# A change to a kernel

A Trainium2 kernel in raw Bass. Each change is traced through the code before it is run; then its result is given, and at the end why.

## The inputs

From the reference program:

~~~python
D_MODEL = 1024
BATCH = 1
SEQ = 256
DEPTH = 1
DEC_BATCH = 8
DEC_SEQ = 4
PAST_LEN = 2048
PAGE_SIZE = 128
N_META = 16
EPS = 1e-6
NEG_INF = -1e30
A_HEADS = 8
A_KV_HEADS = 2
A_HEAD_DIM = 64
A_GROUP = A_HEADS // A_KV_HEADS
WINDOW = 128
ATTN_BLOCK = 128
ROPE_THETA = 500000.0
ROPE_DIM = A_HEAD_DIM // 4
META_PAD = ATTN_BLOCK - N_META
B_HEADS = 4
B_KEY_DIM = 64
B_VAL_DIM = 128
GATE_RANK = 16
GATE_NORMALIZER = 16.0
GLA_CHUNK = 64
PEER_HEADS = 8
PEER_KEYS = 128
PEER_EXPERTS = PEER_KEYS * PEER_KEYS
PEER_QDIM = 128
PEER_HALF = PEER_QDIM // 2
PEER_TOPK = 16
PEER_BLOCK = 256
A_Q_WIDTH = A_HEADS * A_HEAD_DIM
A_KV_WIDTH = A_KV_HEADS * A_HEAD_DIM
B_QK_WIDTH = B_HEADS * B_KEY_DIM
B_V_WIDTH = B_HEADS * B_VAL_DIM
PROJ_SIZES = (A_Q_WIDTH, A_KV_WIDTH, A_KV_WIDTH, B_QK_WIDTH, B_QK_WIDTH, B_V_WIDTH, B_V_WIDTH, GATE_RANK, D_MODEL, D_MODEL)
PROJ_COLS = sum(PROJ_SIZES)
kernel_name = 'hybrid_swa_gla_peer_step'
_drawn_inputs = setup_inputs
def setup_inputs(seed: int = 0) -> dict:
    key = jax.random.key(seed)
    ks = jax.random.split(key, 21)
    def nrm(k, shape, scale):
        return jax.random.normal(k, shape, jnp.float32) * scale
    return {
        'x_prompt': nrm(ks[0], (BATCH, SEQ, D_MODEL), 1.0),
        'x_sample': nrm(ks[1], (DEC_BATCH, DEC_SEQ, D_MODEL), 1.0),
        'cache_k_window': nrm(ks[2], (DEPTH, DEC_BATCH, WINDOW, A_KV_HEADS, A_HEAD_DIM), 1.0),
        'cache_v_window': nrm(ks[3], (DEPTH, DEC_BATCH, WINDOW, A_KV_HEADS, A_HEAD_DIM), 1.0),
        'state_gla': nrm(ks[4], (DEPTH, DEC_BATCH, B_HEADS, B_KEY_DIM, B_VAL_DIM), 0.5),
        'meta_tokens': nrm(ks[5], (N_META, D_MODEL), 1.0),
        'g_norm_mix': 1.0 + nrm(ks[6], (DEPTH, D_MODEL), 0.05),
        'w_in': nrm(ks[7], (DEPTH, D_MODEL, PROJ_COLS), D_MODEL ** -0.5),
        'w_gate_up': nrm(ks[8], (DEPTH, GATE_RANK, B_QK_WIDTH), GATE_RANK ** -0.5),
        'b_gate': nrm(ks[9], (DEPTH, B_QK_WIDTH), 0.1),
        'attn_sinks': nrm(ks[10], (DEPTH, A_HEADS), 0.5),
        'g_gla_norm': 1.0 + nrm(ks[11], (DEPTH, B_VAL_DIM), 0.05),
        'w_branch_a': nrm(ks[12], (DEPTH, A_Q_WIDTH, D_MODEL), A_Q_WIDTH ** -0.5),
        'w_branch_b': nrm(ks[13], (DEPTH, B_V_WIDTH, D_MODEL), B_V_WIDTH ** -0.5),
        'w_out': nrm(ks[14], (DEPTH, D_MODEL, D_MODEL), D_MODEL ** -0.5),
        'g_norm_ffn': 1.0 + nrm(ks[15], (DEPTH, D_MODEL), 0.05),
        'w_peer_q': nrm(ks[16], (DEPTH, D_MODEL, PEER_HEADS * PEER_QDIM), D_MODEL ** -0.5),
        'peer_sub_keys': nrm(ks[17], (DEPTH, PEER_HEADS, 2, PEER_KEYS, PEER_HALF), PEER_HALF ** -0.5),
        'peer_u': nrm(ks[18], (DEPTH, PEER_EXPERTS, D_MODEL), D_MODEL ** -0.5),
        'peer_v': nrm(ks[19], (DEPTH, PEER_EXPERTS, D_MODEL), PEER_HEADS ** -0.5),
        'g_norm_final': 1.0 + nrm(ks[20], (D_MODEL,), 0.05),
    }
def setup_inputs(seed=0):
    import zlib
    import numpy as np
    out = dict(_drawn_inputs(seed))
    spreads = {}
    factors = {'attn_sinks': 8.0}
    for name, (base, spread) in spreads.items():
        noise = np.random.default_rng([zlib.crc32(name.encode()), seed]).standard_normal(out[name].shape)
        drawn = base * np.exp(spread * noise) if base else spread * noise
        out[name] = __import__('jax').numpy.asarray(drawn.astype(out[name].dtype))
    for name, factor in factors.items():
        out[name] = (out[name] * factor).astype(out[name].dtype)
    return out
~~~

## The kernel

This version passes the check below. Parts that the changes do not touch are left out, as marked.

~~~python
from contextlib import ExitStack
import numpy as np
import concourse.bass as bass
from concourse import mybir
F32 = mybir.dt.float32
F32R = mybir.dt.float32r
I32 = mybir.dt.int32
U32 = mybir.dt.uint32
ALU = mybir.AluOpType
ACT = mybir.ActivationFunctionType
AX_X = mybir.AxisListType.X
P = 128
D = 1024
KT = D // P
SEQ, META, DEC_B, DEC_T = 256, 16, 8, 4
SAMP = DEC_B * DEC_T
PAST, META_PAD, WINDOW = 2048, 112, 128
AH, AKV, AD = 8, 2, 64
AG = AH // AKV
ROPE = AD // 4
THETA = 500000.0
BH, BK, BV = 4, 64, 128
CHUNK = 64
RANK = 16
PH, PK, TOPK = 8, 128, 16
# ... lines 26 to 30 left out
A, B, C = 0, 1, 2
# ... lines 32 to 34 left out
NT = 304
NO = 288
AB = 256
# ... lines 38 to 49 left out
def shape_constants():
# ... lines 51 to 88 left out
    half = 8 * np.arange(8)[:, None] + np.arange(P)[None] // 16
    e8 = (q[:, :, None] % 64 == half).reshape(P, -1).astype(np.float32)
    return np.concatenate([c[k] for k in CST] + [e8], 1)
SECOND_GATES = (4, 5, 6, 7, 0, 1, 2, 3)
def psum_jobs():
    jobs = [("gvecT", "v")]
# ... lines 95 to 106 left out
    jobs += [("spT0", "v"), ("spT1", "v"), ("ga2", "a"), ("spv0", "v"), ("spv1", "v"), ("soT0", "v"), ("soT1", "v"),
             ("ga3", "a")]
# ... lines 109 to 119 stand in the diff
DRAINS = {k: [n for n, e in JOBS if e == k] for k in "vax"}
ORDINAL = {n: i + 1 for e in "vax" for i, n in enumerate(DRAINS[e])}
# ... lines 122 to 130 left out
TILE_OF = (C, A, A, A, A, B, B, B, B)
NQ = N_UNITS * GROUPS
SUM_BANK = {C: 4, A: 6, B: 4}
# ... lines 134 to 145 left out
SHARED = [(8, 1)[q // GROUPS] if q < 2 * GROUPS else 2 for q in range(NQ)]
SPREADS = [q for q in range(NQ) if q % GROUPS % SHARED[q] == 0]
# ... lines 148 to 157 stand in the diff
    return n + 1 if n == 0 else n + 2
FINALS = [(C, (0,)), (A, (0, 1, 2, 3)), (B, (0, 1)), (B, (2, 3))]
FULL_AT = [GROUPS, 5 * GROUPS, NQ - 16, NQ]
def route_at(n):
    return 40 + 16 * (n - 2)
# ... lines 163 to 176 stand in the diff
for _n in range(2, N_UNITS):
    if _n > 2:
# ... lines 179 to 182 left out
WORK.sort(key=lambda w: w[2])
WORK_AT = {w[0]: i for i, w in enumerate(WORK)}
WORK_DRAINS = {e: [w[0] for w in WORK if w[1] == e] for e in "va"}
# ... lines 186 to 192 stand in the diff
PIECES = {w[0]: pieces_of(w[0], w[2]) for w in WORK}
def pieces_from(q):
# ... lines 195 to 197 left out
def hybrid_step(nc, x_prompt, x_sample, cache_k, cache_v, state_gla, meta_tokens, g_mix, w_in, w_gate_up, b_gate,
                sinks, g_gla, w_a, w_b, w_out, g_ffn, w_pq, sub_keys, peer_uv, g_final, cst_in,
                y_prompt, y_sample, nk_prompt, nv_prompt, ns_prompt, nk_sample, nv_sample, ns_sample):
    with ExitStack() as ctx:
        def row_bytes(shape):
            return -(-4 * int(np.prod(shape[1:])) // 32) * 32
        def place(at, *tensors):
            found = []
            for name, shape, *dt in tensors:
                found.append(nc.alloc_sbuf_tensor_at(name, shape, *(dt or [F32]), offset=at))
                at += row_bytes(shape)
            assert at <= SB_END, (tensors[-1], at)
            return found, at
        def sem(name):
            return ctx.enter_context(nc.semaphore(name))
        ps = ctx.enter_context(nc.psum_tensor("ps", [P, 8, 512], F32))
        (cst, x, hT, gvec, gT, stat, xqc, gq, gfq, cstat, fst, keys), at = place(
            SB_BASE, ("cst", [P, CST_COLS]), ("x", [P, 2, D]), ("hT", [P, KT, NT]), ("gvec", [19, P]), ("gT", [P, 19]),
            ("stat", [P, 4, 4]), ("xqc", [P, 256]), ("gq", [P, 256]), ("gfq", [P, 256]),
            ("cstat", [P, 4]), ("fst", [P, 3, 4, 4]), ("keys", [P, PH, P]))
        (junk,), _ = place(at - 4096, ("junk", [P, 4, 256]))
        e8raw = junk[:, :, :].rearrange("p a b -> p (a b)")
        yat_at = at
        (yaT, ybT, mT, ring), room_at = place(at, ("yaT", [P, AG, NO]), ("ybT", [P, BH, NO]), ("mT", [P, KT, AB]),
                                              ("ring", [P, RING, 4096]))
# ... lines 223 to 225 left out
        (hrow, xc), _ = place(l_end, ("hrow", [P, 3, D]), ("xc", [P, D]))
        (kcT, vc, kt, ket, qs, so, pss), h_at = place(
            g_at, ("kcT", [P, DEC_B, P]), ("vc", [P, DEC_B, P]), ("kt", [P, 2, NT]), ("ket", [P, 2, NT]),
            ("qs", [P, 2, P]), ("so", [P, 2, P]), ("pss", [P, 2, 160]))
        (qsz,), _ = place(g_at, ("qsz", [P, BH, DEC_B, SAMP]))
# ... lines 231 to 243 stand in the diff
                            ("st", 5120), ("vb", 6144), ("ke", 3072), ("vblk", 4096), ("eb", 2432), ("oss", 192),
                            ("mq", 2432), ("lrT", 1216), ("wgu", 1024)):
            marks[name] = at
            at += shape
        assert at == end, (at, end)
        (kc,), _ = place(marks["st"], ("kc", [P, DEC_B, P]))
# ... lines 250 to 263 stand in the diff
        (qp,), _ = place(marks["vb"] + 4096 + 2048, ("qp", [P, 2, P]))
        (e8, cand, pick, lists, idx, wT), at = place(
            at, ("e8", [P, 8, P], F32R), ("cand", [P, 2, TOPK * TOPK]), ("pick", [P, 2, TOPK, TOPK]),
            ("lists", [P, 4, 8, TOPK]), ("idx", [P, N_UNITS, GROUPS], I32), ("wT", [P, N_UNITS, GROUPS]))
        (wz_all, dots, acts, sv, si, sif, fv, fpos, fij, fijf, eij, rt, wsum), at = place(
            h_at + 16384, ("wz", [P, NS, 32]), ("dots", [P, NS]), ("acts", [P, 2, NS]), ("sv", [P, 2, 2, TOPK]),
            ("si", [P, 2, 2, TOPK], U32), ("sif", [P, 2, TOPK]), ("fv", [P, 2, TOPK]), ("fpos", [P, 2, TOPK], U32),
# ... lines 271 to 277 stand in the diff
        (uv2, uv3), _ = place(t_at[2], ("uv2", [P, 2 * D]), ("uv3", [P, 2 * D]))
        (hlb, uv4), _ = place(ring_at + 32768, ("hlb", [P, 2, D], F32R), ("uv4", [P, 2 * D]))
        (uv5, uv6), _ = place(t_at[0], ("uv5", [P, 2 * D]), ("uv6", [P, 2 * D]))
        (uv7,), _ = place(mt_at, ("uv7", [P, 2 * D]))
        (h2, hla), _ = place(t_at[1], ("h2", [P, 2, D]), ("hla", [P, 2, D], F32R))
        (gffn,), _ = place(yat_at, ("gffn", [P, D]))
# ... lines 284 to 290 left out
        def C_(name):
            at, w = CST_AT[name]
            return cst[:, at:at + w]
        ident = C_("ident")
# ... lines 295 to 300 left out
        quarters_landed, keys_landed, e8_landed, gffn_landed = (sem(k) for k in ("quarters_landed", "keys_landed",
                                                                                "e8_landed", "gffn_landed"))
        mixer_out = sem("mixer_out")
# ... lines 304 to 306 left out
        filled = sem("bank_filled")
# ... lines 308 to 310 left out
        zeroed = sem("zeroed")
# ... lines 312 to 322 left out
        merged, c_merged, decayed = sem("merged"), sem("c_merged"), sem("decayed")
        x2_ready = sem("x2_ready")
# ... lines 325 to 331 stand in the diff
        work_drained = {"v": sem("work_drained_v"), "a": sem("work_drained_a")}
        spread, dotted, gelu_done, factored, wz_ready, combined = (sem(k) for k in (
            "spread", "dotted", "gelu_done", "factored", "wz_ready", "combined"))
        xq_ready, acc_read = sem("xq_ready"), sem("acc_read")
        pool_turn = sem("pool_turn")
        fin_ssq, y_ready = sem("fin_ssq"), sem("y_ready")
        quarter_ssq, scale_ready = sem("quarter_ssq"), sem("scale_ready")
        N_SMALL_IN, N_CACHE_IN, N_MIX_OUT = 2, 4, 8
        def take(eng, job):
            eng.wait_ge(filled, AT[job] + 1)
            return ps[:, AT[job] % 8, :]
        def release(ins, job):
            ins.then_inc(drained[DRAINER[job]], 1)
        def need(eng, *names):
            for name in names:
                eng.wait_ge(drained[DRAINER[name]], ORDINAL[name])
# ... lines 348 to 352 left out
        def work_release(ins, job):
            ins.then_inc(work_drained[WORK[WORK_AT[job]][1]], 1)
        def work_need(eng, job):
            eng.wait_ge(work_drained[WORK[WORK_AT[job]][1]], WORK_ORDINAL[job])
# ... lines 357 to 361 left out
        def unit_dmas(unit):
# ... lines 363 to 374 left out
            at = dict(q=Q0, vb=VB0, gb=GB0, qkb=QB0, ga0=GA0, ga1=GA0 + 512, gr0=GR0, gr1=GR0 + 512)[unit]
            return [(full, w_in_v[:, :, at:at + 512])]
        landed_at, total = {}, [0] * 7
        for name, i, _ in UNITS:
# ... lines 379 to 384 left out
        def _(sp):
            for dst, src in ((gvec[0:8, :], g_mix[0].rearrange("(k p) -> k p", p=P)),
                             (gvec[8:16, :], g_ffn[0].rearrange("(k p) -> k p", p=P)),
                             (gvec[16:18, :], b_gate[0].rearrange("(k p) -> k p", p=P)), (gvec[18:19, :], g_gla)):
                sp.dma_start(dst, src).then_inc(gains_landed, 16)
            sp.dma_start(x[:, A, :], x_prompt[0, 0:128, :]).then_inc(x_in[A], 16)
            sp.dma_start(x[:, B, :], x_prompt[0, 128:256, :]).then_inc(x_in[B], 16)
            sp.dma_start(xc[0:SAMP, :], x_sample.rearrange("b t d -> (b t) d")).then_inc(x_in[C], 16)
            sp.dma_start(xc[SAMP:SAMP + META, :], meta_tokens).then_inc(x_in[C], 16)
# ... lines 394 to 401 stand in the diff
                    sp.wait_ge(mixer_out, 16 * 4)
                for dst, src in unit_dmas(unit):
                    sp.dma_start(dst, src).then_inc(unit_landed[i], 16)
                if unit == "ga0":
                    sp.wait_ge(roped, 3)
                    need(sp, "kv0", "kv1", "kv2")
                    for c0, prompt, sample in ((512, nk_prompt, nk_sample), (640, nv_prompt, nv_sample)):
                        sp.dma_start(prompt[0, 0].rearrange("s g d -> s (g d)"),
                                     qkv[:, B, c0:c0 + P]).then_inc(mixer_out, 16)
                        sp.dma_start(sample[0, :, WINDOW - DEC_T:WINDOW].rearrange("b t g d -> b t (g d)"),
                                     qkv[0:SAMP, C, c0:c0 + P]).then_inc(mixer_out, 16)
                if unit == "gb":
                    for c in range(4):
                        cols, lanes = slice(256 * c, 256 * c + 256), slice(32 * c, 32 * c + 32)
# ... lines 416 to 421 left out
                    sp.dma_start(keys[:, :, :].rearrange("n h (c d) -> n h c d", c=2),
                                 sub_keys[0].rearrange("h c n d -> n h c d")).then_inc(keys_landed, 16)
                if unit == "wq1":
                    sp.wait_ge(states_ready, 4 * 5)
                    for p in range(2):
                        sp.dma_start(ns_prompt[0, 0, 2 * p:2 * p + 2].rearrange("h d e -> (h d) e"),
                                     st[:, 4, p, :]).then_inc(mixer_out, 16)
                    need(sp, "us1.1")
                    for p in range(2):
                        sp.dma_start(ns_sample[0, :, 2 * p:2 * p + 2].rearrange("b h d e -> (h d) b e"),
                                     s0[:, p]).then_inc(mixer_out, 16)
                    sp.wait_ge(filled, AT["kk1"] + 1)
                    sp.dma_start(e8raw, cst_in[:, CST_COLS:CST_COLS + E8_COLS]).then_inc(e8_landed, 16)
            sp.dma_start(gffn[:, :], g_ffn[0:1, :].broadcast_to([P, D])).then_inc(gffn_landed, 16)
            for i, (t, parts) in enumerate(FINALS):
                sp.wait_ge(y_ready, i + 1)
                n, p0 = len(parts), parts[0]
                rows = y_sample.rearrange("b t d -> (b t) d") if t == C else y_prompt[0, 128 * t + 32 * p0:128 * t + 32 * (p0 + n)]
                for c in range(4):
                    cols, lanes = slice(256 * c, 256 * c + 256), slice(32 * c, 32 * c + 32)
                    sp.dma_start(rows[:, cols].rearrange("(q r) e -> r q e", q=n), xq[t][lanes, p0:p0 + n]
                                 ).then_inc(y_out[i], 16)
            sp.wait_ge(mixer_out, 16 * N_MIX_OUT)
            for i in range(len(FINALS)):
                sp.wait_ge(y_out[i], 16 * 4)
            sp.wait_ge(cache_copied, 16 * 2)
        @block.gpsimd
        def _(pool):
# ... lines 450 to 452 left out
            for dst, src in ((wgu[:, :], w_gate_up[0]),
                             (sinkb[:, :], sinks[0:1, :].broadcast_to([P, AH]))):
                pool.dma_start(dst, src).then_inc(small_landed, 16)
            for dst, src in ((kc[:, :, :], cache_k[0].rearrange("b s g d -> s b (g d)")),
# ... lines 457 to 459 left out
                pool.dma_start(dst, src).then_inc(cache_landed, 16)
# ... lines 461 to 464 left out
            for buf in (kz, qh, qs, qzs, pz, atm, ats):
                pool.memset(buf[:], 0.0).then_inc(zeroed, 1)
            pool.wait_ge(zeroed, 7)
            need(pool, "vb2")
            pool.wait_ge(cst_landed, 16)
            pool.wait_ge(filled, AT["spv1"] + 1)
            for m in range(BH):
# ... lines 472 to 478 stand in the diff
            pool.wait_ge(filled, AT["o1"] + 1)
            pool.memset(hlc[:, :].bitcast(F32), 0.0).then_inc(zeroed, 1)
            pool.wait_ge(c_normed, 1)
# ... lines 482 to 489 stand in the diff
                u, s = q // GROUPS, slot_of(q)
# ... lines 491 to 493 left out
                elif q == GROUPS + 16:
                    pool.wait_ge(listed, 3)
# ... lines 496 to 502 stand in the diff
                    pool.wait_ge(work_filled, WORK_AT["wB3"] + 1)
# ... lines 504 to 506 left out
                at = 16 * w + g
# ... lines 508 to 513 left out
        def _(pe):
            def open_(job):
                assert AT[job] == pe_at[0], (job, JOBS[pe_at[0]])
                pe_at[0] += 1
                if AT[job] >= 8:
                    need(pe, JOBS[AT[job] - 8][0])
                return ps[:, AT[job] % 8, :]
            pe_at = [0]
            def close(ins):
                ins.then_inc(filled, 1)
# ... lines 524 to 539 left out
            def turn_normed(t):
                pe.wait_ge(rows_normed, t + 1)
                r = ROWS[t]
                for half in range(2):
                    bank = open_(f"hT{t}.{half}").rearrange("p (k r) -> p k r", k=4)
                    for k in range(4):
                        c0 = (4 * half + k) * P
# ... lines 547 to 605 left out
            def second_gate(mt):
                unit_ready(pe, f"gr{mt // 4}")
                cols_of(f"gr{mt // 4}", f"gr{mt}", (mt % 4) * P, P, AB)
# ... lines 609 to 626 left out
            def branch(out, unit, mt, rows):
                w = slot(unit, 4)
                unit_ready(pe, unit)
                for j in range(4):
                    ins = pe.matmul(out, w[:, j, mt * P:mt * P + P], rows[:, j, 0:AB], start=(j == 0), stop=(j == 3))
                return ins
# ... lines 633 to 731 left out
            for h in range(BH):
                lanes = slice(SAMP * h, SAMP * h + SAMP)
                pe.matmul(bank[lanes, 0:BV], ats[:, h, :], vb[0:SAMP, C, h * BV:h * BV + BV], start=True, stop=False)
            for b in range(DEC_B):
                for h in range(BH):
                    lanes = slice(SAMP * h, SAMP * h + SAMP)
# ... lines 738 to 747 left out
            def sample_update(p):
                pe.wait_ge(decayed, 1)
                pe.wait_ge(vblk_ready, 2 * p + 2)
# ... lines 751 to 758 stand in the diff
                bank = open_(f"o{t}")
                need(pe, f"AT{t}")
# ... lines 761 to 769 left out
            def turn_read(t):
                bank = open_(f"ybT{t}").rearrange("p (j r) -> p j r", j=BH)
                need(pe, f"o{t}")
# ... lines 773 to 789 stand in the diff
            turn_read(A)
# ... lines 791 to 793 left out
            for m in range(2):
# ... lines 795 to 800 stand in the diff
            need(pe, "pqC")
# ... lines 802 to 823 stand in the diff
                for k in range(4):
# ... lines 825 to 833 left out
            def head_queries(bank, n):
                t, h0 = TILE_OF[n], 2 * ((n - 1) % 4)
# ... lines 836 to 841 left out
                for hh in range(2):
                    c0 = (h0 + hh) % 4 * P
# ... lines 844 to 847 left out
            def first_queries(bank, part):
# ... lines 849 to 852 left out
                for k in (2 * part, 2 * part + 1):
                    for hh in range(2):
                        ins = pe.matmul(bank[:, hh * P:hh * P + P], w[:, k, hh * P:hh * P + P],
                                        hT[:, k, COL[A]:COL[A] + P], start=(k == 0 and hh == 0), stop=True,
                                        skip_group_check=True)
                return ins
# ... lines 859 to 871 stand in the diff
                q = SPREADS[k]
                t, g = TILE_OF[q // GROUPS], pick_of(q)[0]
                rows, v = (hlc[:, :], g % 4) if t == C else (hl[t][:, g // 8, :], g % 8)
# ... lines 875 to 889 left out
            def combine(q):
# ... lines 891 to 901 left out
                bank, c0 = SUM_BANK[t] + part // 2, part % 2 * 256
# ... lines 903 to 907 left out
            def out_quarter(out, t, i, part):
# ... lines 909 to 911 left out
                for k in range(4 * part, 4 * part + 4):
                    c0 = i % 2 * 256
# ... lines 914 to 916 left out
            def turn_rows(out, t, half):
                pe.wait_ge(rows_normed, 4 + t)
                bank = out.rearrange("p (k r) -> p k r", k=4)
                for k in range(4):
                    c0 = (4 * half + k) * P
                    ins = pe.transpose(bank[:, k, :], h2[:, t, c0:c0 + P], ident)
                return ins
            def turn_quarter(out, i):
                work_need(pe, f"wA{i}")
                for m in range(2):
                    c0 = 256 * i + m * P
# ... lines 928 to 978 left out
        def _(act):
            def drains(job):
                assert DRAINS["a"][a_at[0]] == job, (job, DRAINS["a"][a_at[0]])
                a_at[0] += 1
                return take(act, job)
            a_at, spare = [0], mT[:, 0:4, 0:256]
            def copy(out, in_, job):
                release(act.activation(out, in_, ACT.Copy), job)
# ... lines 987 to 1043 left out
            def keep_gate(mt):
                copy(mT[:, mt, :], drains(f"ga{mt}")[:, 0:AB], f"ga{mt}")
            def quarter_gate(n, job):
                release(act.activation(sgq[:, n, :], drains(job)[:, 0:256], ACT.Sigmoid), job)
# ... lines 1048 to 1075 left out
            keep_gate(3)
            turn(B)
# ... lines 1078 to 1100 stand in the diff
                rms(oss[:, t, 2, :], oss[:, t, 0, :]).then_inc(o_root, 1)
            act.wait_ge(x2_ready, 1)
            act.activation(sgq[:, 0, :], xqc[:, :], ACT.Square, scale=D ** -0.5, accum_out=cstat[:, 0:1]
                           ).then_inc(c_ssq, 1)
            release(rms(cstat[:, 2:3], drains("sqC")[:, 0:1]), "sqC")
            def keep_second(mt):
                job = f"gr{mt}"
                release(act.activation(sgb[:, mt, :], drains(job)[:, 0:AB], ACT.Sigmoid), job)
            need(act, "ybT1")
            keep_second(SECOND_GATES[0])
# ... lines 1111 to 1117 stand in the diff
                for c in range(4):
                    ins = act.activation(hlc[64 * half:64 * half + 32, 256 * c:256 * c + 256],
                                         part[32 * c:32 * c + 32, :].bitcast(F32), ACT.Copy)
            ins.then_inc(h2_split, 1)
            def list_exp(n):
                act.wait_ge(fv_ready, lists_made(n))
                scale = stat[:, A, 3:4] if TILE_OF[n] == A else 1.0
                act.activation(rt[:, 2:4], rt[:, 2:4], ACT.Exp, scale=scale).then_inc(w_exp, 1)
# ... lines 1126 to 1130 left out
            def high_rows(t):
# ... lines 1132 to 1134 left out
                for half in range(2):
                    act.activation(hl[t][:, half, :], h2[:, t, :], ACT.Copy).then_inc(h2_high, 1)
# ... lines 1137 to 1140 left out
            def quarter_squares(i):
                work_need(act, f"wA{i}")
# ... lines 1143 to 1150 stand in the diff
            def weigh(q):
                u, s = q // GROUPS, q % NS
                g, w = pick_of(q)
                at = 16 * w + g
# ... lines 1155 to 1168 left out
                act.activation(wz[s], C_("slots")[:, 32 * (g % 4):32 * (g % 4) + 32], ACT.Copy,
                               scale=acts[:, 1, s:s + 1]).then_inc(wz_ready, 1)
            def keep_work(job):
# ... lines 1172 to 1176 left out
                if job[0] == "t":
                    for m in range(2):
                        k = 2 * n + m
                        ins = act.activation(hT[:, k, COL[A]:COL[A] + P], bank[:, m * P:m * P + P], ACT.Copy,
                                             scale=gT[:, 8 + k:9 + k])
# ... lines 1182 to 1242 left out
        def _(dve):
# ... lines 1244 to 1248 left out
            def drains(job):
                assert DRAINS["v"][v_at[0]] == job, (job, DRAINS["v"][v_at[0]])
                v_at[0] += 1
                return take(dve, job)
# ... lines 1253 to 1378 left out
            for b in range(DEC_B):
                c0 = (b % 4) * 32
# ... lines 1381 to 1403 left out
            for grp in range(2):
                job = f"spT{grp}"
                bank = drains(job)
                for b in range(4):
                    c0 = b * 32
# ... lines 1409 to 1414 left out
            for grp in range(2):
                job = f"soT{grp}"
                bank = drains(job)
                for g in range(AKV):
                    lanes = slice(g * AD, g * AD + AD)
                    c0 = 256 + grp * 16
                    out = yaT[lanes, :, c0:c0 + 16].rearrange("p j (b t) -> p j b t", t=DEC_T)
                    src = bank[lanes, 0:P].rearrange("p (b h t) -> p h b t", b=4, h=AH)[:, 4 * g:4 * g + 4]
# ... lines 1423 to 1425 left out
            for h in range(BH):
                src = qh[:, h, 256:288].unsqueeze(1).broadcast_to([P, DEC_B, SAMP])
                ins = dve.tensor_tensor(qsz[:, h], src, C_("batch").rearrange("p (b i) -> p b i", b=DEC_B), ALU.mult)
            ins.then_inc(qsz_ready, 1)
            for t in ORDER:
                job, r = f"AT{t}", OUTS[t]
                bank = drains(job)[0:r, 0:BH * r].rearrange("p (h i) -> p h i", h=BH)
# ... lines 1433 to 1435 left out
            last = [288 + META - 1, CHUNK - 1, 2 * CHUNK - 1, 3 * CHUNK - 1, 4 * CHUNK - 1]
            for n in range(5):
# ... lines 1438 to 1441 left out
                for p in range(2):
                    for hh in range(2):
                        lanes = slice(hh * BK, hh * BK + BK)
                        src = bank[lanes, p * 256 + hh * BV:p * 256 + hh * BV + BV]
# ... lines 1446 to 1456 left out
                dve.engine_nop().then_inc(states_ready, 1)
            job = "o2"
            bank = drains(job)
# ... lines 1460 to 1469 stand in the diff
            need(dve, "cga")
            job = "cza"
# ... lines 1472 to 1475 left out
            need(dve, "cgr")
# ... lines 1477 to 1482 stand in the diff
                    job = f"us{p}.{i}"
                    bank = drains(job).rearrange("p (b e) -> p b e", b=4)
                    part = s0[:, p, 4 * i:4 * i + 4, :]
                    release(dve.tensor_tensor(part, part, bank, ALU.add), job)
            def keep_read(t):
# ... lines 1488 to 1491 left out
                rows = yb[:, t, :].rearrange("r (h e) -> r h e", h=BH)
                release(dve.tensor_tensor(rows, bank.rearrange("r (h e) -> r h e", h=BH),
                                          oss[:, t, 3, :].unsqueeze(2).broadcast_to([P, BH, BV]), ALU.mult), job)
            def gate_read(t):
# ... lines 1496 to 1507 stand in the diff
            dve.wait_ge(quarters_landed, 16 * 12)
            release(dve.tensor_tensor(xqc[:, :], xqc[:, :], bank[:, 0:256], ALU.add), job)
            need(dve, job)
            dve.engine_nop().then_inc(x2_ready, 1)
            need(dve, "sqC")
# ... lines 1513 to 1532 stand in the diff
                if side == "a":
                    return dve.tensor_tensor(mT[:, m, :], bank[:, 0:AB], mT[:, m, :], ALU.mult)
                return dve.tensor_tensor(sgb[:, m, :], bank[:, 0:AB], sgb[:, m, :], ALU.mult)
            def merge_end(m):
                dve.tensor_tensor(mT[:, m, :], mT[:, m, :], sgb[:, m, :], ALU.add).then_inc(merged, 1)
# ... lines 1538 to 1652 left out
            def take_list(n, bank):
                dve.tensor_copy(idx[:, n, :], bank[:, 0:32]).then_inc(listed, 1)
                return dve.tensor_copy(wT[:, n, :], bank[:, 32:64])
            need(dve, "psC")
            for step in range(14):
                route_step(0, step)
            ins = take_list(0, drains_list())
            release(ins, "list0")
# ... lines 1661 to 1672 stand in the diff
                return dve.tensor_copy(wT[:, 1, cols], bank[:, 16:32])
            def dot(q):
# ... lines 1675 to 1677 left out
                half = half_of(SPREAD_OF[q])
                rows = ps[:, half:half + 2, :]
                u = uv[slot_of(q)][:, 0:D].rearrange("p (a b) -> p a b", a=2)
                dve.tensor_tensor_reduce(u, rows, u, 1.0, 0.0, ALU.mult, ALU.add, dots[:, s:s + 1]).then_inc(dotted, 1)
            def drain_work(job, q):
# ... lines 1683 to 1688 left out
                elif job[0] == "w":
# ... lines 1690 to 1692 left out
                    if n == 3:
                        work_need(dve, job)
                        dve.engine_nop().then_inc(x2_ready, 1)
                elif job[0] == "l":
# ... lines 1697 to 1701 left out
                    dve.engine_nop().then_inc(weights_listed, 1)
# ... lines 1703 to 1791 left out
~~~

## The check

Each version is built for the chip and then run in the instruction-level simulator with its race detector on. The run must end, and the outputs must be finite and agree with the reference within bounds. A version can fail by a data race, a semaphore race, a deadlock, NaN or inf, wrong values, a read of memory that it has not written, or a refusal by the build. The simulator fills memory that was never written with NaN and refuses most reads of bytes that still belong to an earlier tile.

## Change 1, to the kernel above

~~~diff
--- before.py
+++ after.py
@@ -109,11 +109,11 @@
     jobs += [(f"pTB.{i}", "a") for i in range(4)] + [("ga4", "a"), ("pvB", "a")]
     jobs += [(f"keT{t}", "a") for t in ORDER] + [(f"AT{t}", "v") for t in ORDER] + [("ga5", "a")]
     jobs += [(f"up{n}", "v") for n in range(5)] + [("ga6", "a"), ("ga7", "a"), ("o2", "v"), ("cgr", "a"), ("ybT2", "v")]
-    jobs += [("cza", "v"), ("czb", "v"), ("us0.0", "v"), ("us0.1", "v"), ("o0", "v"), ("mTq", "v"), ("us1.0", "v"),
-             ("us1.1", "v"), ("o1", "v"), ("woC", "v"), ("sqC", "a"), ("ybT0", "v"), ("ybT1", "v"), ("hTC", "v"), ("gr4", "a"), ("pqC", "a"), ("pqTC", "a"),
-             ("kk0", "v"), ("kk1", "v"), ("gr5", "a"), ("psC", "a")]
-    jobs += [(f"gr{m}", "a") for m in SECOND_GATES[2:7]] + [("list0", "x"), (f"gr{SECOND_GATES[7]}", "a"),
-                                                           ("za0", "v"), ("zb0", "v")]
+    jobs += [("cza", "v"), ("czb", "v"), ("o0", "v"), ("mTq", "a"), ("o1", "v"), ("woC", "v"), ("us0.0", "v"),
+             ("us0.1", "v"), ("sqC", "a"), ("ybT0", "v"), ("ybT1", "v"), ("hTC", "v"), (f"gr{SECOND_GATES[0]}", "a"),
+             ("us1.0", "v"), ("us1.1", "v"), ("kk0", "v"), ("kk1", "v"), ("pqC", "a"), ("pqTC", "a"), ("psC", "a")]
+    jobs += [(f"gr{m}", "a") for m in SECOND_GATES[1:6]] + [("list0", "x")]
+    jobs += [(f"gr{m}", "a") for m in SECOND_GATES[6:8]]
     return jobs
 JOBS = psum_jobs()
 AT = {name: i for i, (name, _) in enumerate(JOBS)}
@@ -148,10 +148,10 @@
 SPREAD_OF = [sum(p <= q for p in SPREADS) - 1 for q in range(NQ)]
 HALF_ROUTE = (((0, 1, 2, 3), (4, 5, 6, 7), (8, 9, 10, 11), (12,)),
               ((0, 1), (2, 3), (4, 5, 6), (7, 8, 9), (10, 11), (12,)))
-ROUTE_FROM = (19, 31)
+ROUTE_FROM = (20, 31)
 FIRST_ROUTE = {ROUTE_FROM[w] + i: (w, steps) for w in range(2) for i, steps in enumerate(HALF_ROUTE[w])}
-QUARTER_AT = (13, 15, 16, 17)
-NORM_AT, HIGH_AT, LOW_AT = (23, 56), (24, 66), (26, 74)
+QUARTER_AT = (14, 16, 17, 18)
+NORM_AT, HIGH_AT, LOW_AT = (24, 56), (25, 66), (27, 74)
 def half_of(k):
     return 0 if SPREADS[k] < GROUPS else 2 * ((k + 1) % 2)
 def lists_made(n):
@@ -163,14 +163,14 @@
 def steps_at(n, q):
     return (q - route_at(n),) if 0 <= q - route_at(n) < 14 else ()
 WORK = []
-MERGES = [f"z{_s}{_m}" for _s in "ab" for _m in range(1, KT)]
-MERGE_AT = (-1, -1, 0, 1, 2, 3, 3, 4, 5, 6, 7, 7, 8, 9)
+MERGES = [f"z{_s}{_m}" for _s in "ab" for _m in range(KT)]
+MERGE_AT = (-1, -1, 0, 1, 2, 3, 3, 4, 5, 6, 7, 7, 8, 9, 10, 11)
 for _i, _z in enumerate(MERGES):
     WORK += [(_z, "v", MERGE_AT[_i], MERGE_AT[_i] + (1 if _z == "zb7" else 2), (5, 6, 7, 2)[_i % 4])]
-WORK += [("wA0", "v", 11, 12, 5), ("wA1", "v", 13, 14, 6), ("wA2", "v", 14, 15, 7), ("wA3", "v", 16, 16, 5),
-         ("tA0", "a", 13, 14, 2), ("tA1", "a", 15, 16, 2), ("tA2", "a", 15, 16, 6), ("tA3", "a", 16, 16, 2),
-         ("pq1", "a", 17, 17, 3), ("ps1", "a", 17, 17, 7), ("la1", "v", 22, 22, 2), ("lb1", "v", 36, 36, 5)]
-for _i, (_q, _b) in enumerate(((19, 5), (21, 7), (24, 6), (26, 5))):
+WORK += [("wA0", "v", 12, 13, 5), ("wA1", "v", 14, 15, 6), ("wA2", "v", 15, 16, 7), ("wA3", "v", 17, 17, 5),
+         ("tA0", "a", 14, 15, 2), ("tA1", "a", 16, 17, 2), ("tA2", "a", 16, 17, 6), ("tA3", "a", 17, 17, 2),
+         ("pq1", "a", 18, 18, 3), ("ps1", "a", 18, 18, 7), ("la1", "v", 23, 23, 2), ("lb1", "v", 36, 36, 5)]
+for _i, (_q, _b) in enumerate(((20, 5), (22, 7), (25, 6), (27, 5))):
     WORK += [(f"wB{_i}", "v", _q, _q + (1 if _i == 1 else 2), _b)]
 WORK += [("hB0", "a", 57, 57, 5), ("hB1", "a", 58, 58, 4), ("pq2", "a", 33, 34, 5), ("ps2", "a", 37, 38, 5),
          ("fq0", "a", 36, 37, 4)]
@@ -186,7 +186,7 @@
 WORK_ORDINAL = {n: i + 1 for e in "va" for i, n in enumerate(WORK_DRAINS[e])}
 def pieces_of(job, last):
     if job == "pq1":
-        return 14, 16, 17, 17
+        return 15, 17, 18, 18
     if job in ("wA0", "wA2"):
         return last, last
     return (last - 1, last) if job[0] == "w" else (last,)
@@ -231,13 +231,12 @@
         (qzs, pz, pnT, qh, atm), at = place(
             h_at, ("qzs", [P, DEC_B, P]), ("pz", [P, 2, 4 * P]), ("pnT", [SAMP, 2, P]), ("qh", [P, BH, NT]),
             ("atm", [P, 2, BH, P]))
-        (osq,), _ = place(h_at, ("osq", [P, 2 * BH, BV]))
         (ropet,), _ = place(h_at - 1280, ("ropet", [P, 10, 2 * ROPE]))
         (ats, kTs, sinkb, sinkr, sinkt, soft, softs, gate, yb, ybq, s0, st, vb, ke, vblk, eb, oss, _, lrT, wgu), end = place(
             at, ("ats", [SAMP, BH, SAMP]), ("kTs", [P, SAMP]), ("sinkb", [P, AH]), ("sinkr", [P, 1]),
             ("sinkt", [P, AH]), ("soft", [P, 6, AH]), ("softs", [P, 6, 2]), ("gate", [P, BH, NO]), ("yb", [P, 2, 512]),
             ("ybq", [P, BV]), ("s0", [P, 2, DEC_B, BV]), ("st", [P, 5, 2, BV]), ("vb", [P, 3, 512]),
-            ("ke", [P, 3, 2, P]), ("vblk", [SAMP, DEC_B, BV]), ("eb", [P, 2, NT]), ("oss", [P, 3, 4, BH]),
+            ("ke", [P, 3, 2, P]), ("vblk", [P, DEC_B, BV]), ("eb", [P, 2, NT]), ("oss", [P, 3, 4, BH]),
             ("spent", [P, 2, NT]), ("lrT", [RANK, NT]), ("wgu", [RANK, 256]))
         marks = {}
         for name, shape in (("ats", 512), ("small", 128 + 32 * 3 + 192 + 64), ("gate", 4608), ("yb", 4608), ("s0", 8192),
@@ -250,14 +249,15 @@
         (bcum,), _ = place(marks["mq"], ("bcum", [P, 2, NT]))
         (mq, mTc), _ = place(marks["mq"], ("mq", [P, 256]), ("mTc", [P, KT, SAMP]))
         (sgq,), _ = place(marks["lrT"], ("sgq", [P, 2, 256]))
-        (vblk1,), _ = place(h_at + 4096, ("vblk1", [SAMP, DEC_B, BV]))
-        vblks = (vblk, vblk1)
+        vblks = (vblk[0:SAMP], vblk[64:64 + SAMP])
         vbT = sm[:, 0:5, :].rearrange("p h k -> p (h k)")[:, 0:BH * NT].rearrange("p (h n) -> p h n", h=BH)
         xrow = (x[:, 0, :], x[:, 1, :], xc[:, :])
         t_at = [room_at, l_end, g_at, h_at]
         (sgb,), _ = place(marks["gate"], ("sgb", [P, KT, AB]))
-        (kbd, sc), at = place(marks["s0"], ("kbd", [P, PH, 2 * PK]), ("sc", [P, 2, 2, 2 * PK]))
-        assert at <= marks["vb"]
+        (sc,), at = place(marks["s0"], ("sc", [P, 2, 2, 2 * PK]))
+        assert at <= marks["st"]
+        (keysT,), at = place(marks["st"], ("keysT", [P, PH, PK]))
+        assert at <= marks["st"] + 4096
         (hlc, hiq, loq, qpc, pqc), at = place(
             marks["vb"], ("hlc", [P, D], F32R), ("hiq", [P, 256], F32R), ("loq", [P, 256], F32R),
             ("qpc", [P, 2, P]), ("pqc", [P, 256]))
@@ -271,7 +271,8 @@
             ("fij", [P, 2, TOPK], U32), ("fijf", [P, 2, TOPK]), ("eij", [P, 2, TOPK]), ("rt", [P, 4, TOPK]),
             ("wsum", [P, 2, 2]))
         assert at <= marks["gate"], (at, marks["gate"])
-        (htc, h2q), _ = place(marks["eb"] - 1024, ("htc", [P, KT, SAMP]), ("h2q", [P, 256]))
+        (htc,), _ = place(marks["mq"], ("htc", [P, KT, SAMP]))
+        (h2q,), _ = place(marks["eb"], ("h2q", [P, 256]))
         tslots = [nc.alloc_sbuf_tensor_at(f"tslot{i}", [P, 4096], F32, offset=t) for i, t in enumerate(t_at)]
         wz = [wz_all[:, s, :] for s in range(NS)]
         (uv0, uv1), _ = place(ring_at + 16384, ("uv0", [P, 2 * D]), ("uv1", [P, 2 * D]))
@@ -325,7 +326,7 @@
         c_ssq, c_normed, c_high, c_low = (sem(k) for k in ("c_ssq", "c_normed", "c_high", "c_low"))
         h2_high, h2_split = sem("h2_high"), sem("h2_split")
         e8_ready = sem("e8_ready")
-        kbd_ready = sem("kbd_ready")
+        keys_turned = sem("keys_turned")
         fv_ready, w_exp, routed = sem("fv_ready"), sem("w_exp"), sem("routed")
         listed, weights_listed = sem("listed"), sem("weights_listed")
         work_filled = sem("work_filled")
@@ -394,8 +395,6 @@
             for unit, i, last in UNITS:
                 if last in WORK_AT:
                     sp.wait_ge(work_filled, WORK_AT[last] + 1)
-                elif last == "o1":
-                    need(sp, "o1")
                 elif last:
                     sp.wait_ge(filled, AT[last] + 1)
                 if unit == "wa":
@@ -472,7 +471,7 @@
                 if m == 2:
                     pool.wait_ge(filled, AT["us0.1"] + 1)
                 src = vb[0:SAMP, C, m * BV:m * BV + BV].unsqueeze(1).broadcast_to([SAMP, DEC_B, BV])
-                pool.tensor_tensor(vblks[m % 2][:, :, :], src,
+                pool.tensor_tensor(vblks[m % 2], src,
                                    C_("batch_rows")[0:SAMP].unsqueeze(2).broadcast_to([SAMP, DEC_B, BV]), ALU.mult
                                    ).then_inc(vblk_ready, 1)
             pool.wait_ge(vblk_ready, BH)
@@ -482,8 +481,6 @@
             pool.tensor_copy(hiq[:, :], h2q[:, :]).then_inc(c_high, 1)
             pool.wait_ge(c_high, 1)
             pool.tensor_tensor(loq[:, :], h2q[:, :], hiq[:, :].bitcast(F32), ALU.subtract).then_inc(c_low, 1)
-            pool.wait_ge(mixer_out, 16 * N_MIX_OUT)
-            pool.memset(kbd[:, :, :], 0.0).then_inc(zeroed, 1)
             pool.wait_ge(e8_landed, 16)
             pool.tensor_copy(e8[:, :, :].rearrange("p v m -> p (v m)"), e8raw).then_inc(e8_ready, 1)
             def gather(q):
@@ -496,7 +493,7 @@
                 elif q % GROUPS == 0:
                     pool.wait_ge(listed, lists_made(u))
                 if q == 0:
-                    pool.wait_ge(filled, AT["gr2"] + 1)
+                    pool.wait_ge(filled, AT["woC"] + 1)
                 if q == 2:
                     pool.wait_ge(filled, AT["gr3"] + 1)
                 if q == WIDER:
@@ -751,8 +748,8 @@
                 for i in range(2):
                     bank = open_(f"us{p}.{i}")
                     for hh in range(2):
-                        lanes = slice(BK * hh, BK * hh + BK)
-                        ins = pe.matmul(bank[lanes, :], ke[0:SAMP, C, p, lanes], vblks[hh][:, 4 * i:4 * i + 4, :],
+                        lanes, rows = slice(BK * hh, BK * hh + BK), slice(64 * hh, 64 * hh + SAMP)
+                        ins = pe.matmul(bank[lanes, :], ke[rows, C, p, lanes], vblks[hh][:, 4 * i:4 * i + 4, :],
                                         start=True, stop=True)
                     close(ins)
             def read_states(t):
@@ -773,17 +770,16 @@
                 for h in range(BH):
                     ins = pe.transpose(bank[:, h, :], yb[:, t, h * BV:h * BV + BV], ident)
                 close(ins)
-            sample_update(0)
             read_states(A)
             bank = open_("mTq")
             pe.wait_ge(c_merged, 1)
             for m in range(2):
                 ins = pe.transpose(bank[:, m * P:m * P + P], mq[:, m * P:m * P + P], ident)
             close(ins)
-            sample_update(1)
             read_states(B)
             need(pe, "mTq")
             quarters_of("wo", "woC", mTc)
+            sample_update(0)
             bank = open_("sqC")
             pe.wait_ge(c_ssq, 1)
             close(pe.matmul(bank[:, 0:1], C_("quad"), cstat[:, 0:1], start=True, stop=True))
@@ -795,6 +791,13 @@
                 ins = pe.transpose(bank[:, m * P:m * P + P], h2q[:, m * P:m * P + P], ident)
             close(ins)
             second_gate(SECOND_GATES[0])
+            sample_update(1)
+            pe.wait_ge(keys_landed, 16)
+            for i in range(2):
+                bank = open_(f"kk{i}").rearrange("p (h n) -> p h n", h=4)
+                for h in range(4):
+                    ins = pe.transpose(bank[:, h, :], keys[:, 4 * i + h, :], ident)
+                close(ins)
             need(pe, "hTC")
             quarters_of("wq", "pqC", htc)
             bank = open_("pqTC")
@@ -802,22 +805,17 @@
             for b in range(2):
                 ins = pe.transpose(bank[:, b * P:b * P + P], pqc[:, b * P:b * P + P], ident)
             close(ins)
-            pe.wait_ge(keys_landed, 16)
-            for i in range(2):
-                bank = open_(f"kk{i}").rearrange("p (h n) -> p h n", h=4)
-                for h in range(4):
-                    ins = pe.transpose(bank[:, h, :], keys[:, 4 * i + h, :], ident)
-                close(ins)
-            second_gate(SECOND_GATES[1])
             bank = open_("psC")
             need(pe, "pqTC")
-            pe.wait_ge(kbd_ready, 1)
+            pe.wait_ge(keys_turned, 1)
             for b in range(2):
-                for c in range(4):
-                    ins = pe.matmul(bank[32 * c:32 * c + 32, 256 * b:256 * b + 256], qpc[:, b, 32 * c:32 * c + 32],
-                                    kbd[:, 2 * c + b, :], start=True, stop=True)
+                for half in range(2):
+                    lanes, c0 = slice(64 * half, 64 * half + 64), 256 * b + PK * half
+                    for c in range(4):
+                        ins = pe.matmul(bank[32 * c:32 * c + 32, c0:c0 + PK], qpc[lanes, b, 32 * c:32 * c + 32],
+                                        keysT[lanes, 2 * c + b, :], start=True, stop=True)
             close(ins)
-            for mt in SECOND_GATES[2:7]:
+            for mt in SECOND_GATES[1:6]:
                 second_gate(mt)
             def spread_lists(bank, n):
                 pe.wait_ge(routed, lists_made(n))
@@ -859,13 +857,14 @@
             def head_scores(bank, n):
                 h0 = 2 * ((n - 1) % 4)
                 for hh in range(2):
-                    ins = pe.matmul(bank[:, hh * 256:hh * 256 + 256], qp[:, hh, :], kbd[:, h0 + hh, :],
-                                    start=True, stop=True)
+                    for half in range(2):
+                        lanes, k0 = slice(64 * half, 64 * half + 64), 256 * hh + PK * half
+                        ins = pe.matmul(bank[:, k0:k0 + PK], qp[lanes, hh, :], keysT[lanes, h0 + hh, :],
+                                        start=True, stop=True)
                 return ins
             close(spread_lists(open_("list0"), 0))
-            second_gate(SECOND_GATES[7])
-            close(branch(open_("za0")[:, 0:AB], "wa", 0, yaT))
-            close(branch(open_("zb0")[:, 0:AB], "wb", 0, ybT))
+            for mt in SECOND_GATES[6:8]:
+                second_gate(mt)
             need(pe, *(DRAINS[e][-1] for e in "vax"))
             pe.wait_ge(e8_ready, 1)
             def spread_rows(k):
@@ -1078,23 +1077,27 @@
             for t in ORDER:
                 job, r = f"keT{t}", ROWS[t]
                 bank = drains(job).rearrange("p (c d) -> p c d", c=4)
+                if t == C:
+                    act.activation(ke[64:64 + SAMP, C], bank[0:SAMP, 0:2, :], ACT.Copy)
                 copy(ke[0:r, t], bank[0:r, 0:2, :], job)
             for mt in range(5, KT):
                 keep_gate(mt)
             load_sqrt()
             bank = take(act, "o2")
-            act.activation(osq[:, 0, :], bank[:, 0:BV], ACT.Square, scale=BV ** -0.5,
+            act.activation(ybq[:, :], bank[:, 0:BV], ACT.Square, scale=BV ** -0.5,
                            accum_out=oss[:, C, 0, 0:1]).then_inc(o_squared, 1)
             act.wait_ge(o_squared, 1)
             rms(oss[:, C, 2, 0:1], oss[:, C, 0, 0:1]).then_inc(o_root, 1)
             quarter_gate(1, "cgr")
             need(act, "ga7")
             act.activation(mT[:, :, :], mT[:, :, :], ACT.Sigmoid).then_inc(first_gate_ready, 1)
+            bank = drains("mTq")[:, 0:256].rearrange("p (m c r) -> p c m r", m=2, c=4)
+            copy(mTc[:, :, :].rearrange("p (c m) r -> p c m r", m=2), bank, "mTq")
             for t in (A, B):
                 bank = take(act, f"o{t}")
                 act.wait_ge(o_squared, t + 1)
                 for h in range(BH):
-                    ins = act.activation(osq[:, BH * t + h, :], bank[:, h * BV:h * BV + BV], ACT.Square,
+                    ins = act.activation(sgq[:, h // 2, h % 2 * BV:h % 2 * BV + BV], bank[:, h * BV:h * BV + BV], ACT.Square,
                                          scale=BV ** -0.5, accum_out=oss[:, t, 0, h:h + 1])
                 ins.then_inc(o_squared, 1)
                 act.wait_ge(o_squared, t + 2)
@@ -1111,7 +1114,7 @@
             need(act, "us1.1")
             copy(pqc[:, :], drains("pqC")[:, 0:256], "pqC")
             copy(qpc[:, :, :].rearrange("p b r -> p (b r)"), drains("pqTC")[:, 0:256], "pqTC")
-            keep_second(SECOND_GATES[1])
+            act.wait_ge(mixer_out, 16 * N_MIX_OUT)
             copy(sc[:, 0].rearrange("r h n -> r (h n)"), drains("psC"), "psC")
             act.wait_ge(c_low, 1)
             for half, part in enumerate((hiq, loq)):
@@ -1143,8 +1146,8 @@
                 cols = slice(256 * i, 256 * i + 256)
                 act.activation(h2[:, A, cols], x[:, A, cols], ACT.Square, scale=D ** -0.5,
                                accum_out=fst[:, A, 1, i:i + 1]).then_inc(quarter_ssq, 1)
-            keep_second(SECOND_GATES[2])
-            keep_second(SECOND_GATES[3])
+            for mt in SECOND_GATES[1:4]:
+                keep_second(mt)
             list_exp(0)
             for mt in SECOND_GATES[4:]:
                 keep_second(mt)
@@ -1460,10 +1463,6 @@
             dve.wait_ge(o_root, 1)
             link(dve.reciprocal(oss[:, C, 3, 0:1], oss[:, C, 2, 0:1]))
             release(dve.tensor_scalar(ybq[:, :], bank[:, 0:BV], oss[:, C, 3, 0:1], None, ALU.mult), job)
-            for p in range(2):
-                decay = eb[:, p, 256:288].rearrange("p (b t) -> p b t", t=DEC_T)[:, :, DEC_T - 1:DEC_T]
-                ins = dve.tensor_tensor(s0[:, p], s0[:, p], decay.broadcast_to([P, DEC_B, BV]), ALU.mult)
-            ins.then_inc(decayed, 1)
             job = "ybT2"
             bank = drains(job)[:, 0:P].rearrange("p (j r) -> p j r", j=BH)
             release(dve.tensor_tensor(ybT[:, :, 256:NO], bank, gate[:, :, 256:NO], ALU.mult), job)
@@ -1477,6 +1476,10 @@
             release(dve.tensor_tensor(sgq[:, 1, :], bank[:, 0:256], sgq[:, 1, :], ALU.mult), job)
             need(dve, job)
             dve.tensor_tensor(mq[:, :], mq[:, :], sgq[:, 1, :], ALU.add).then_inc(c_merged, 1)
+            for p in range(2):
+                decay = eb[:, p, 256:288].rearrange("p (b t) -> p b t", t=DEC_T)[:, :, DEC_T - 1:DEC_T]
+                ins = dve.tensor_tensor(s0[:, p], s0[:, p], decay.broadcast_to([P, DEC_B, BV]), ALU.mult)
+            ins.then_inc(decayed, 1)
             dve.wait_ge(decayed, 1)
             def sample_state(p):
                 for i in range(2):
@@ -1496,12 +1499,7 @@
                 job, cols = f"ybT{t}", slice(COL[t], COL[t] + P)
                 bank = drains(job).rearrange("p (j r) -> p j r", j=BH)
                 release(dve.tensor_tensor(ybT[:, :, cols], bank, gate[:, :, cols], ALU.mult), job)
-            sample_state(0)
             keep_read(A)
-            job = "mTq"
-            bank = drains(job)[:, 0:256].rearrange("p (m c r) -> p c m r", m=2, c=4)
-            release(dve.tensor_copy(mTc[:, :, :].rearrange("p (c m) r -> p c m r", m=2), bank), job)
-            sample_state(1)
             keep_read(B)
             job = "woC"
             bank = drains(job)
@@ -1513,20 +1511,19 @@
             link(dve.reciprocal(cstat[:, 3:4], cstat[:, 2:3]))
             dve.scalar_tensor_tensor(out=h2q[:, :], in0=xqc[:, :], scalar=cstat[:, 3:4], in1=gq[:, :], op0=ALU.mult,
                                      op1=ALU.mult).then_inc(c_normed, 1)
+            sample_state(0)
             gate_read(A)
             gate_read(B)
             job = "hTC"
             bank = drains(job)[:, 0:256].rearrange("p (m c r) -> p c m r", m=2, c=4)
             release(dve.tensor_copy(htc[:, :, :].rearrange("p (c m) r -> p c m r", m=2), bank), job)
-            dve.wait_ge(zeroed, 9)
+            sample_state(1)
             for i in range(2):
                 job = f"kk{i}"
                 bank = drains(job).rearrange("p (h n) -> p h n", h=4)
-                dve.tensor_copy(kbd[0:64, 4 * i:4 * i + 4, 0:PK], bank[0:64])
-                ins = dve.tensor_copy(kbd[64:P, 4 * i:4 * i + 4, PK:2 * PK], bank[64:P])
-                release(ins, job)
+                release(dve.tensor_copy(keysT[:, 4 * i:4 * i + 4, :], bank), job)
             need(dve, "kk1")
-            dve.engine_nop().then_inc(kbd_ready, 1)
+            dve.engine_nop().then_inc(keys_turned, 1)
             def merge(bank, side, m):
                 if side == "b":
                     need(dve, f"gr{m}")
@@ -1661,12 +1658,6 @@
             need(dve, "list0")
             dve.engine_nop().then_inc(weights_listed, 1)
             dve.wait_ge(first_gate_ready, 1)
-            for m in range(1):
-                for side in "ab":
-                    job = f"z{side}{m}"
-                    release(merge(drains(job), side, m), job)
-                need(dve, job)
-                merge_end(m)
             def take_half(w, bank):
                 cols = slice(16 * w, 16 * w + 16)
                 dve.tensor_copy(idx[:, 1, cols], bank[:, 0:16]).then_inc(listed, 1)
~~~

### Trace

1. The hunks in order.
- `jobs`: a new order from `cza` on; `mTq` moves to "a"; `za0` and `zb0` leave.
- `ROUTE_FROM`, `QUARTER_AT`, `NORM_AT`, `HIGH_AT`, `LOW_AT`, `MERGES`, `WORK`, `pieces_of`: one turn later, with 16 merges.
- Placement: `osq` and `vblk1` go; `vblk` gets 128 partitions; `kbd` becomes `keysT` in `st`; `sc` moves to `s0`; `htc` moves to `mq`.
- Semaphores: `kbd_ready` becomes `keys_turned`.
- SP: the special `o1` wait goes.
- Pool: `vblks[m % 2]`; the `mixer_out` wait and `kbd` memset go; gather 0 waits for `woC`.
- PE: row-64 operands in `sample_update`; moved updates and key transposes; half-height score matmuls; gates.
- ACT: a second `ke` copy, squares into `ybq` and `sgq`, `mTq`, a `mixer_out` wait.
- DVE: decay, `sample_state` and `mTq` move; `zeroed` 9 goes; keys are copied whole; the first merges leave.

2. Job order against PE. Number `cza` 0, `czb` 1, `o0` 2, `mTq` 3, `o1` 4, `woC` 5, `us0.*` 6 and 7, `sqC` 8, `ybT0` 9, `ybT1` 10, `hTC` 11, `gr4` 12, `us1.*` 13 and 14, `kk0` 15, `kk1` 16, `pqC` 17, `pqTC` 18, `psC` 19, gates 5, 6, 7, 0, 1 at 20 to 24, `list0` 25, `gr2` 26, `gr3` 27. The PE text opens them in this order where printed.

3. Does a drain come too late for its bank? DVE runs `czb`, `o0`, `o1`, `woC`, then `need(dve, "sqC")`, then `us0.*`. Job 8 needs job 0 only, so `sqC` fills before `us0` is drained. Job 14 needs 6, job 15 needs 7, job 19 needs `hTC`. ACT drains `mTq`, `sqC`, `gr4`, `pqC`, `pqTC`, `psC`, 5, 6, 7, 0, 1, 2, 3, as in the list. `list0` needs 17, which ACT drains before `list_exp(0)`. No cycle appears.

4. Can the ACT wait on `mixer_out` hang? The count is 4 + 2 + 2 = 8, and 16 * 8 = 128 is expected. The last two DMAs need `us1.1`, which DVE drains before `kk0`. They are issued under `wq1`; its `last` is in the omitted `UNITS`. The old code needed the same 128 before `psC`, so nothing printed closes a loop.

5. `sample_update`. Pool writes `vblk[64:96]` at m = 1 and 3; m = 2 waits for `us0.1`, and PE waits for `vblk_ready` 2, then 4. `ke[64:96, C]` is written by ACT ahead of the releasing `copy`, on a FIFO engine. The operands both start at row 64 and K is 32. The second matmul writes lanes 64 to 127, the first 0 to 63: other quadrants. All bytes read are written.

6. Squares. Is `sgq` still live when tile A writes it? ACT first drains `mTq`, which PE fills after `c_merged`, which follows the DVE read of `sgq[:, 1, :]`. B follows `o_squared` 2. `ybq` is written by ACT, then by DVE behind `o_root`. Both close. With `osq` gone from `h_at`, waiting for `o1` filled covers the PE reads of `qh` and `atm`.

7. Decay and `mTc`. Decay reads `eb` before DVE writes `h2q` over it, and `o2` was drained before `s0` changes. `mTc` is 1024 bytes after `mq`; PE does `need(pe, "mTq")`. `htc` covers `mq`, whose PE read precedes `hTC` on filled.

8. `keysT` is 8 * 128 * 4 = 4096 bytes, `st` slots 0 to 3; the prompt state DMA reads slot 4. PE read those slots in `o0` and `o1`, before `kk0`. `sc` is 4096 bytes over `s0[:, 0]`, guarded by the 128 wait. Gather 0 also takes the `q % GROUPS == 0` wait on `listed`, unless the omitted first branch catches it.

9. Score matmuls. For `psC`, `half` 0 takes rows 0 to 63 and `half` 1 rows 64 to 127. Both write `bank[32*c:32*c+32, ...]`, at b = 0 columns 0 to 127 and 128 to 255: the same bank and quadrant. `head_scores` does it over all 128 output partitions. Values are right: each `start=True` clears bits, not data, and nothing accumulates. As for timing, the PSUM page of the Trainium skill says two TensorE writes from different row tiles of one tiling mode into one bank and quadrant raise a collision, and software must keep them apart. No wait stands between `half` 0 and `half` 1; the old full-height `kbd` product used one row tile. This hazard is real on the chip; whether the simulator flags it is not shown.

10. What did `dve.wait_ge(zeroed, 9)` carry? The ninth increment was the `kbd` memset, queued on Pool behind both reads of `h2q` (`hiq` copy, `loq` subtract). It ordered those reads before later DVE writes. Offsets from `marks["vb"]`: `hlc` to 4096, `hiq` 5120, `loq` 6144, `qpc` 7168, `pqc` 8192; `e8` 8192 to 12288; `cand` 12288 to 14336. `eb` starts at 6144 + 3072 + 4096 = 13312, so `h2q` is 13312 to 14336, exactly `cand[:, 1]`.

11. Does another path order Pool's read before DVE's `cand` write? DVE reaches `route_step(0, ...)` after `need(dve, "psC")`. `psC` needs `keys_turned` (DVE), `pqTC` (ACT), and the filled chain. Pool's `vblk_ready` 4 comes before its `c_normed` wait, so it says nothing of `h2q`. `c_low` is waited for by ACT only after its `psC` copy, too late for that release. `w_exp` follows `c_low`, but it gives the weights after `fv` is picked from the candidates. `e8_ready` is printed as a PE wait after `list0`. No printed edge joins them. The routing lines are left out, so the use of `cand[:, 1]` for the second head is inferred from its shape.

12. `WORK`. `zb7` is due at 12 and `wA0` starts at 12; the merges and quarters shift by one together. The sort and pieces lines are partly omitted, and no mismatch is printed.

13. Forecast. No deadlock, unwritten read or wrong value emerges. Two ordering gaps do: the removed `zeroed` 9 wait leaves Pool's `h2q` reads unordered against DVE's writes to the same bytes, and the split score matmuls put two row tiles in one bank and quadrant. Both belong to the data race class; the first is the likelier to be reported, with doubt left by the omitted routing lines.

Verdict before the run: it fails with a data race (chance of passing: 40 in 100).

### Result

The version failed with a data race.

~~~text
PsumBankConflict: PSUM bank conflict (core 0): PE WRITE(ps) and the earlier PE WRITE(ps) both use PSUM bank 7, partitions 0-31, and nothing orders them: the earlier instruction is PE instruction #672 and engine PE is only synchronized with PE instructions through #671. PSUM collision: two Tensor Engine matmuls from different row tiles (stationary operands at SBUF partitions 0 and 64, tiling mode 64x32) write the same PSUM bank quadrant (partitions 0-31 and 0-31) without ordering. The PE array runs different row tiles of one tiling mode concurrently; on trn2 this is NRT error 1004 (PSUM_COLLISION) at 4 or more fp32 columns per matmul and silently wrong sums at 1-2 columns.
Prior Instruction I-2612 :  PE Matmult wait:S[keys_turned]>=1 out=[dt.float32@ps_set+3584:[[4096, 32], [1, 128]]] in=[dt.float32@keysT_114_set:[[1024, 64], [1, 128]], dt.float32@qpc_118_set:[[256, 64], [1, 32]]] start_tensor_calc=True stop_tensor_calc=True tile_size=(64, 32) tile_position=(0, 0) 
Current Instruction I-2616 :  PE Matmult out=[dt.float32@ps_set+3712:[[4096, 32], [1, 128]]] in=[dt.float32@keysT_114_set+65536:[[1024, 64], [1, 128]], dt.float32@qpc_118_set+16384:[[256, 64], [1, 32]]] start_tensor_calc=True stop_tensor_calc=True tile_size=(64, 32) tile_position=(64, 0) 
~~~

## Trying a fix

Step 9 found it: in `psC`, #672 reads `keysT` at partition 0, I-2616 at 64; both write bank 7, partitions 0-31, unordered. A wait must part the halves, also in `head_scores`, keeping `keysT`. The `h2q` gap of steps 10 and 11 is closed by a `c_low` wait.

~~~diff
--- before.py
+++ after.py
@@ -327,5 +327,5 @@
         h2_high, h2_split = sem("h2_high"), sem("h2_split")
         e8_ready = sem("e8_ready")
-        keys_turned = sem("keys_turned")
+        keys_turned, half_scored = sem("keys_turned"), sem("half_scored")
         fv_ready, w_exp, routed = sem("fv_ready"), sem("w_exp"), sem("routed")
         listed, weights_listed = sem("listed"), sem("weights_listed")
@@ -809,10 +809,17 @@
             need(pe, "pqTC")
             pe.wait_ge(keys_turned, 1)
-            for b in range(2):
-                for half in range(2):
+            halves_at = [0]
+            def end_half(ins):
+                halves_at[0] += 1
+                ins.then_inc(half_scored, 1)
+                pe.wait_ge(half_scored, halves_at[0])
+            for half in range(2):
+                for b in range(2):
                     lanes, c0 = slice(64 * half, 64 * half + 64), 256 * b + PK * half
                     for c in range(4):
                         ins = pe.matmul(bank[32 * c:32 * c + 32, c0:c0 + PK], qpc[lanes, b, 32 * c:32 * c + 32],
                                         keysT[lanes, 2 * c + b, :], start=True, stop=True)
+                if half == 0:
+                    end_half(ins)
             close(ins)
             for mt in SECOND_GATES[1:6]:
@@ -857,9 +864,11 @@
             def head_scores(bank, n):
                 h0 = 2 * ((n - 1) % 4)
-                for hh in range(2):
-                    for half in range(2):
+                for half in range(2):
+                    for hh in range(2):
                         lanes, k0 = slice(64 * half, 64 * half + 64), 256 * hh + PK * half
                         ins = pe.matmul(bank[:, k0:k0 + PK], qp[lanes, hh, :], keysT[lanes, h0 + hh, :],
                                         start=True, stop=True)
+                    if half == 0:
+                        end_half(ins)
                 return ins
             close(spread_lists(open_("list0"), 0))
@@ -1652,4 +1661,5 @@
                 return dve.tensor_copy(wT[:, n, :], bank[:, 32:64])
             need(dve, "psC")
+            dve.wait_ge(c_low, 1)
             for step in range(14):
                 route_step(0, step)
~~~

All row-0 products now complete before the first row-64 product starts, in `psC` and in every `head_scores` call; the counter follows emission order. The `c_low` wait depends only on `c_normed` and earlier Pool work, so it closes no loop. One more semaphore is used, likely within the supply. The left-out lines could still hold another fault behind the first, such as a placement or a unit count, but the two known gaps are closed. Chance of passing: 77 in 100.

The patched version passed the check.

The pass confirms that both splits are clean with the `half_scored` waits; the patched version was not run on a chip. The patch cures the PSUM fault and keeps `keysT`. The `c_low` wait restores the order that the `kbd` memset gave. No run left out only the `head_scores` hunk or only that wait. The first is needed by the same rule as in `psC`, since its halves also share a bank and its quadrants. The need for the second rests on routing lines that are left out.

## Why change 1 failed

The PSUM page of the Trainium skill and the message give the same deciding rule: TensorE writes from different row tiles of one tiling mode into one bank and quadrant must be ordered by software, and disjoint columns do not help. Before the change each product over `kbd` used all 128 rows, so one row tile wrote the bank. A chip would be harmed: the page measures error 1004 at 4 or more fp32 columns, and each matmul here writes 128.

The trace in hindsight. Step 9 decided it. Its doubt "whether the simulator flags it is not shown" is settled by the message.

Step 13 is false in "the first is the likelier to be reported": the report is the PSUM pair.
Step 12 is false in "shift by one together": the first merges stay at -1, and `zb7` goes from 9 to 11 while `wA0` goes from 11 to 12.
Step 1's "one turn later" is too wide: `ROUTE_FROM` keeps 31 and `lb1` keeps 36.

No run reported the second gap, of steps 10 and 11.
Steps 4, 6, 8, 11 and 12 lean partly on left-out lines.

To carry over. When two matmuls come from different row tiles, as when a full-height matmul is split into products whose operands start at different SBUF partitions, check whether they write the same PSUM bank and quadrant, disjoint columns included. If they do and are of one tiling mode, check whether a semaphore wait or an explicit drain orders one after the other.
